# A change to a kernel

A Trainium2 kernel in raw Bass. Each change is traced through the code before it is run; then its result is given, and at the end why.

## The inputs

From the reference program:

~~~python
D_MODEL = 1024
BATCH = 1
SEQ = 256
DEPTH = 2
GRID_W = 64
CTX_LEN = 256
Q_BLOCK = 128
ROPE_THETA = 10000.0
NORM_EPS = 1e-6
GQA_HEADS = 6
GQA_KV_HEADS = 2
GQA_GROUP = GQA_HEADS // GQA_KV_HEADS
HEAD_DIM = 64
MLA_HEADS = 6
MLA_NOPE = 64
MLA_ROPE = 32
MLA_QK = MLA_NOPE + MLA_ROPE
MLA_V = 64
MLA_Q_RANK = 256
MLA_KV_RANK = 128
POOL_WINDOWS = (2, 4, 8, 16)
POOL_GROUPS = len(POOL_WINDOWS)
POOL_GROUP_DIM = 64
POOL_WIDTH = POOL_GROUPS * POOL_GROUP_DIM
MIX_WIDTH = GQA_HEADS * HEAD_DIM + MLA_HEADS * MLA_V + POOL_WIDTH
IN_SIZES = (GQA_HEADS * HEAD_DIM, GQA_KV_HEADS * HEAD_DIM, GQA_KV_HEADS * HEAD_DIM,
            MLA_Q_RANK, MLA_KV_RANK, MLA_ROPE, POOL_WIDTH)
IN_WIDTH = sum(IN_SIZES)
D_FF = 4 * D_MODEL
N_MOD = 6
A_HEADS = 8
A_HEAD_DIM = 64
A_V_DIM = 2 * A_HEAD_DIM
A_WIDTH = A_HEADS * A_V_DIM
B_HEADS = 8
B_QK_DIM = 64
B_V_DIM = 128
B_WIDTH = B_HEADS * B_V_DIM
CONV_WIDTH = 4
CHUNK = 64
EPS = 1e-6
NEG_INIT = -1e30
D_IN = sum(SPLITS)
def setup_inputs(seed=0):
    out = dict(first_inputs(seed))
    for name, value in second_inputs(seed + 1).items():
        if name != "x":
            out[name + "_2"] = value
    return out
def setup_inputs(seed=0):
    import zlib
    import numpy as np
    out = dict(_drawn_inputs(seed))
    spreads = {}
    factors = {'g_q_gqa': 8.0,
     'g_k_gqa': 8.0,
     'g_cq': 8.0,
     'g_ckv': 6.669,
     'g_q_mla': 8.0,
     'g_k_mla': 8.0,
     'ls_pool': 2.789,
     'norm_g_2': 4.148,
     'q_norm_g_2': 8.0,
     'k_norm_g_2': 8.0,
     'lambda_qk_2': 2.895,
     'attn_norm_g_2': 8.0,
     'conv_b_2': 7.731,
     'igate_b_2': 64.0,
     'mlstm_norm_g_2': 8.0}
    for name, (base, spread) in spreads.items():
        noise = np.random.default_rng([zlib.crc32(name.encode()), seed]).standard_normal(out[name].shape)
        drawn = base * np.exp(spread * noise) if base else spread * noise
        out[name] = __import__('jax').numpy.asarray(drawn.astype(out[name].dtype))
    for name, factor in factors.items():
        out[name] = (out[name] * factor).astype(out[name].dtype)
    return out
~~~

## The kernel

This version passes the check below. Parts that the changes do not touch are left out, as marked.

~~~python
import math
from contextlib import ExitStack
import numpy as np
import concourse.bass as bass
from concourse import mybir
F32 = mybir.dt.float32
F32R = mybir.dt.float32r
BF16 = mybir.dt.bfloat16
I32 = mybir.dt.int32
ALU = mybir.AluOpType
ACT = mybir.ActivationFunctionType
AX_X = mybir.AxisListType.X
P = 128
# ... lines 14 to 19 left out
DEPTH = 2
# ... lines 21 to 52 left out
RA = {"b_mod": 0, "g1": 48, "g2": 56, "ls": 64, "gq": 66, "gk": 67, "gcq": 68, "gckv": 70, "gqm": 71, "gkm": 72,
      "cctx": 73, "clat": 81}
NRA = 89
RB = {"g": 0, "gq": 8, "gk": 9, "ga": 10, "gm": 11, "cb": 12, "cw": 20, "ib": 52, "fb": 53, "lam": 54}
# ... lines 57 to 275 left out
    before = []
# ... lines 277 to 287 left out
    after = [((name, l, n), m, (b, name, 4 * n + m)) for name in AFTER for n in range(2) for m in range(4)]
    return before, mid, after
def plan_slots():
    slots = []
    for i in range(DEPTH):
        if i == 0:
            slots += [("mod", i, n) for n in MOD_ORDER]
        slots += [("win", i, n) for n in range(3)]
        if i == 0:
            slots += [("mod", i, n) for n in range(MOD_FIRST, MOD_NORM[0])]
        slots += [("wout", i, n) for n in range(2)]
        if i == 0:
            slots += [("mod", i, n) for n in MOD_NORM]
        for j, key in enumerate(mlp_slots(i)):
            slots.append(key)
            if i == 0 and j < N_LATE:
                slots.append(("mod", 1, j))
# ... lines 305 to 310 left out
def last_product(key):
    name, i, n = key
    a = ("a", i)
    if name == "mod":
# ... lines 315 to 318 left out
def program(nc, A, out):
# ... lines 320 to 323 left out
    with ExitStack() as ctx:
# ... lines 325 to 352 left out
        four = sb("four", [P, 32])
        mod = sb("mod", [P, DEPTH, 48, 2])
# ... lines 355 to 365 left out
        small = sb("small", [P, 64])
# ... lines 367 to 371 left out
        IDENT = cc("ident")
# ... lines 373 to 474 left out
        nt_ready = sem("nt_ready")
        h_ready = sem("h_ready")
# ... lines 477 to 509 left out
        dve_chain = sem("dve_chain")
# ... lines 511 to 513 left out
        def bank(key):
            return ps[:, use[key][0], :]
# ... lines 516 to 522 left out
        def drain(ins, key):
            ins.then_inc(drained[use[key][0]], 1)
# ... lines 525 to 527 left out
        def mod_row(n):
            return mod_rows[n % 4 if n not in MOD_NORM else MOD_NORM.index(n)]
# ... lines 530 to 613 left out
        for key in slots:
            if key[0] == "mod" and key[1] == 1:
# ... lines 616 to 699 left out
        def _(sp):
            sp.dma_start(IDENT, A["consts"][:, 0:P]).then_inc(ident_landed, 16)
# ... lines 702 to 705 left out
            def source(key):
                name, i, n = key
                if name == "mod":
# ... lines 709 to 724 left out
            for n, key in enumerate(slots):
# ... lines 726 to 734 left out
                src = source(key) if key[0] == "mod" else source(key).rearrange("(k p) c -> p k c", p=P)
# ... lines 736 to 740 left out
        def _(pool):
            chain = [0]
            def link(ins):
                chain[0] += 1
                ins.then_inc(pool_chain, 1)
                pool.wait_ge(pool_chain, chain[0])
# ... lines 747 to 757 left out
            def squares_summed(key, T):
                made, done = summed_at[key]
                for k in range(1, KC - 1):
# ... lines 761 to 763 left out
                    nc.gpsimd.tensor_tensor(sum_slot(0, T), sum_slot(0, T), sum_slot(k, T), ALU.add).then_inc(sq_summed, 1)
            def rope_units(tag, units, part):
                n = roped_before(tag, part)
                for name, kind, _ in units:
# ... lines 768 to 774 left out
                    nc.gpsimd.tensor_tensor(lat, lat, rs[0:parts, n % 2, :], ALU.add).then_inc(roped, 1)
                    n += 1
            for i in range(DEPTH):
# ... lines 778 to 790 left out
                if i:
                    await_drained(pool, (tag, "shifted"))
                    for c in range(2):
                        u = upad[:, c, 1, PAD:PAD + SEQ]
                        link(nc.gpsimd.tensor_scalar(u, u, small[:, 24 + c:25 + c], None, ALU.add))
                for c in range(2):
                    u = upad[:, c, s0:s1, :]
                    a, b, d = (w[:, s0:s1, :] for w in wsum)
                    link(nc.gpsimd.tensor_tensor(a[:, :, 1:PW], u[:, :, 0:PW - 1], u[:, :, 1:PW], ALU.add))
                    link(nc.gpsimd.tensor_tensor(b[:, :, 2:PW - 1], a[:, :, 1:PW - 2], a[:, :, 3:PW], ALU.add))
                    if c == 1:
                        link(nc.gpsimd.tensor_tensor(a[:, :, 4:PW - 3], b[:, :, 2:PW - 5], b[:, :, 6:PW - 1], ALU.add))
                        link(nc.gpsimd.tensor_tensor(b[:, :, 8:PW - 8], a[:, :, 4:PW - 12], a[:, :, 12:PW - 4], ALU.add))
# ... lines 804 to 817 left out
            for l in range(DEPTH):
# ... lines 819 to 821 left out
                def heads_scaled(p):
# ... lines 823 to 826 left out
                    link(nc.gpsimd.tensor_scalar(x, ms, 1.0 / P, EPS, ALU.mult, ALU.add))
                    link(nc.gpsimd.tensor_scalar(y.bitcast(I32), x.bitcast(I32), -0.5, ROOT_SEED, ALU.mult, ALU.add))
                    link(nc.gpsimd.tensor_scalar(x, x, -0.5, None, ALU.mult))
                    for _ in range(3):
                        link(nc.gpsimd.tensor_tensor(ms, y, y, ALU.mult))
                        link(nc.gpsimd.tensor_tensor(ms, ms, x, ALU.mult))
                        link(nc.gpsimd.tensor_scalar(ms, ms, 1.5, None, ALU.add))
# ... lines 834 to 851 left out
                for c in range(8):
                    await_drained(pool, (tag, "outa", c))
                    await_drained(pool, (tag, "outb", c))
                    nc.gpsimd.tensor_tensor(tgaT[:, c, :], tgaT[:, c, :], zt[:, c % 2, :], ALU.add).then_inc(u_summed, 1)
        @block.tensor
        def _(pe):
# ... lines 858 to 869 left out
            def slot(key):
                n = slot_no[key]
                pe.wait_ge(slot_landed[n % RING], landed_at[n])
                return ring[:, n % RING, :, :]
            mm = nc.tensor.matmul
            tr = nc.tensor.transpose
            def squares(key, ones, parts, T, chunks, between=None):
                b = start_bank(key)
                for j in range(chunks):
                    if between and j == chunks // 2:
                        between()
                    n = n_sq[0]
                    n_made[0] += 1
                    pe.wait_ge(sq_ready, n_made[0])
                    last = mm(b[0:parts, 0:T], ones, sq[0:parts, n % SQ, 0:T], start=(j == 0), stop=(j == chunks - 1))
                    if j < chunks - 1:
                        last.then_inc(sq_used, 1)
                    n_sq[0] += 1
                fill(last, key)
            def summed_squares(key, T):
                b = start_bank(key)
                made, done = summed_at[key]
                n_made[0] += KC
                pe.wait_ge(sq_summed, done + KC - 2)
                mm(b[:, 0:T], cc("ones"), sum_slot(0, T), start=True, stop=False)
                pe.wait_ge(sq_ready, made + KC)
                fill(mm(b[:, 0:T], cc("ones"), sum_slot(KC - 1, T), start=False, stop=True), key)
            def mean_squares(tag, name):
                parts, t0, T, dsts, _, ones, _, _ = unit_of(tag, name)
                squares((tag, name, "ms"), ones, parts, T, len(dsts))
            def rotate(tag, name):
                parts, t0, T, dsts, _, _, _, (rot, _, _) = unit_of(tag, name)
                key = (tag, name, "rot")
                b = start_bank(key)
                lat = dsts[0] if tag[0] == "b" else dsts[0][:, LAT - t0:]
                await_drained(pe, (tag, name, 0))
                fill(mm(b[0:parts, 0:SEQ], rot, lat, start=True, stop=True), key)
            def run_units(tag, units, main, tail=()):
                n, in_step = len(units), tag[0] == "b"
                for j in range(n + ROT_LAG):
                    if j < n:
                        main(units[j][0])
                    elif j - n < len(tail):
                        tail[j - n]()
                    if 0 <= j - ROT_LAG and is_roped(units[j - ROT_LAG][0]):
                        rotate(tag, units[j - ROT_LAG][0])
                    if in_step and j in (1, 2):
                        for name, _, _ in units[0:2 * (j - 1)]:
                            mean_squares(tag, name)
                    elif 0 <= j - MS_LAG < n and units[j - MS_LAG][1] == "norm":
                        mean_squares(tag, units[j - MS_LAG][0])
                    if tag == ("a", 0) and j < n and units[j][0] in MOD_UNITS:
                        mod_products(MOD_UNITS[units[j][0]], range(KC))
            def params_transposed(s):
                pe.wait_ge(rows_landed[s], 16 * sum(1 for row in param_rows() if row[0] == s))
                b = start_bank(("prm", s))
                n = NRA if s < DEPTH else NRB
                fill(tr(b[:, 0:n], prow[0:n, s, :], cc("ident", n, n)), ("prm", s))
            pe.wait_ge(ident_landed, 16)
            pe.wait_ge(ctx_landed, 16)
            for t, g in X_ORDER:
                if (t, g) == (2, 0):
                    params_transposed(0)
                    pe.wait_ge(x_landed, 16)
                b = start_bank(("x", t, g))
                for j in range(4):
                    c = 4 * g + j
                    last = tr(b[:, j * P:(j + 1) * P], x_tok[:, t, c * P:(c + 1) * P], IDENT)
                fill(last, ("x", t, g))
            def mod_products(n, ks):
                key = (("a", 0), "modrow", n)
                b = start_bank(key) if ks[0] == 0 else bank(key)
                w = slot(("mod", 0, n))
                for k in ks:
                    strip = slice(32 * (k % 4), 32 * (k % 4) + 32)
                    last = mm(b[strip, :], cwide[:, k, :], w[:, k, :], start=(k < 4), stop=(k >= 4))
                if k == KC - 1:
                    fill(last, key)
            def mod_column(n):
                key = (("a", 0), "modcol", n)
# ... lines 950 to 956 stand in the diff
                b = start_bank(key)
                pe.wait_ge(acc_ready, 2 * (j + 1))
                for m in range(4):
                    last = tr(b[:, m * P:(m + 1) * P], mod_acc[:, j % 2, s, m * P:(m + 1) * P], IDENT)
                fill(last, key)
            source = [None]
            def await_chunk(k):
                if source[0]:
                    sem_, before, step = source[0]
                    pe.wait_ge(sem_, before + step * (k + 1))
                    if k == KC - 1:
                        source[0] = None
            def split_product(n, hi, lo, T, order=tuple(range(KC))):
                key = granules[n][2]
                b = start_bank(key)
                pe.wait_ge(lo_ready, n + 1)
                w_hi, w_lo = gran_bufs[n]
                for j, k in enumerate(order):
                    await_chunk(j)
                    mm(b[:, 0:T], w_hi[:, k, :], hi(k), start=(j == 0), stop=False)
                    mm(b[:, 0:T], w_hi[:, k, :], lo(k), start=False, stop=False)
                    last = mm(b[:, 0:T], w_lo[:, k, :], hi(k), start=False, stop=(j == KC - 1))
                fill(last, key)
            def split_products_in_step(n0, hi, lo, T, third=False):
                keys = [granules[n0 + g][2] for g in range(2 + third)]
                banks = [start_bank(key) for key in keys]
                def chunk(g, k):
                    w_hi, w_lo = gran_bufs[n0 + g]
                    b = banks[g][:, 0:T]
                    mm(b, w_hi[:, k, :], hi(k), start=(k == 0), stop=False)
                    mm(b, w_hi[:, k, :], lo(k), start=False, stop=False)
                    last = mm(b, w_lo[:, k, :], hi(k), start=False, stop=(k == KC - 1))
                    if k == KC - 1:
                        fill(last, keys[g])
                pe.wait_ge(lo_ready, n0 + 2)
                for k in range(KC):
                    await_chunk(k)
                    chunk(0, k)
                    chunk(1, k)
                    if third and k == 1:
                        pe.wait_ge(lo_ready, n0 + 3)
                    if third and k % 2 and k < KC - 1:
                        chunk(2, k // 2)
                for k in range(KC // 2 - 1, KC if third else 0):
                    chunk(2, k)
            def plain_product(key, w, m, cols, src, T):
                b = start_bank(key)
                for k in range(KC):
                    await_chunk(k)
                    last = mm(b[0:cols, 0:T], w[:, k, m:m + cols], src(k), start=(k == 0), stop=(k == KC - 1))
                fill(last, key)
            h_seen = [0]
            pooled_seen = [0]
            ru = [0]
            for i in range(DEPTH):
                tag = ("a", i)
                if i == 0:
                    pe.wait_ge(const_landed, 16)
                    pe.wait_ge(silu_made, 1)
                    mod_products(MOD_ORDER[0], range(KC))
                    squares((tag, "n1"), cc("ones"), P, TOK, KC, lambda: mod_products(MOD_ORDER[1], range(KC)))
                else:
                    summed_squares((tag, "n1"), TOK)
                    w = slot(("win", i, 2))
                    for c in range(2):
                        cols = slice(MROPE + P * c, MROPE + P * (c + 1))
                        b = start_bank((tag, f"p{c}", 0))
                        for k in range(KC):
                            pe.wait_ge(ahead_made, k + 1)
                            last = mm(b[:, 0:SEQ], w[:, k, cols], ahead[:, k, :], start=(k == 0), stop=(k == KC - 1))
                        fill(last, (tag, f"p{c}", 0))
                    b = start_bank((tag, "shifted"))
                    pe.wait_ge(shift_summed, KC)
                    for c in range(2):
                        last = mm(b[:, 2 * c:2 * c + 2], shifted[:, c * P:(c + 1) * P], cc("ones", n=2), start=True, stop=True)
                    fill(last, (tag, "shifted"))
                if i == 0:
                    mod_column(MOD_ORDER[0])
                    mod_column(MOD_ORDER[1])
                    for n in MOD_ORDER[2:]:
# ... lines 1037 to 1042 left out
                def main(name):
# ... lines 1044 to 1085 left out
                    elif name[:2] == "km":
# ... lines 1087 to 1092 left out
                        fill(mm(b[MNOPE:MQK, :], four[:, :], krT[:, :], start=True, stop=True), (tag, name, 0))
# ... lines 1094 to 1107 left out
                for j in range(steps + 3):
# ... lines 1109 to 1132 left out
                    if 0 <= j - 2 < steps:
                        tiles = sets[groups[(j - 2) // 2][1]][1]
                        for u in (2 * j - 4, 2 * j - 3):
                            b = start_bank((tag, "t", u))
                            pe.wait_ge(p_ready, p_base + u + 1)
                            for t in range(tiles):
                                last = tr(b[:, t * P:(t + 1) * P], weights(u)[:, t * P:(t + 1) * P], IDENT)
# ... lines 1140 to 1197 left out
            for l in range(DEPTH):
# ... lines 1199 to 1217 left out
                for n, m in [(n, m) for n in range(2) for m in range(4)]:
# ... lines 1219 to 1221 left out
                    if (n, m) == (0, 0):
# ... lines 1223 to 1226 left out
                        fill(mm(b[:, 0:2], cc("ones", HD), small[0:HD, 16:18], start=True, stop=True), key)
                    if (n, m) == (1, 0):
# ... lines 1229 to 1231 left out
                        for t in range(2):
                            last = tr(b[:, t * P:(t + 1) * P], rstd[:, root_slot[l], t * P:(t + 1) * P], IDENT)
# ... lines 1234 to 1268 left out
                for step in range(STEPS):
                    first, others = mid_of(step)
                    u = step - 2
                    if 0 <= u < UNITS:
# ... lines 1273 to 1275 left out
                        for j in range(i + 1):
                            last = tr(b[:, j * P:(j + 1) * P], pb[:, u % 3, j * P:(j + 1) * P], IDENT)
# ... lines 1278 to 1317 left out
                    if step == 3:
# ... lines 1319 to 1321 left out
                        for q in range(2):
                            for t in range(2):
                                last = tr(b[:, 8 * (2 * q + t):8 * (2 * q + t) + 8], gates[0:8, 5 + q, t * P:(t + 1) * P],
# ... lines 1325 to 1327 left out
                    if 0 <= p < 2 * NH2 and not odd:
                        b = start_bank((tag, "oT", p))
                        pe.wait_ge(on_scaled, 4 * NH2 * l + 2 * p + 2)
                        for i in range(2):
                            last = tr(b[:, i * P:(i + 1) * P], on[:, p % 2, i, :], IDENT)
# ... lines 1333 to 1343 left out
            for t in range(2):
                for g in range(2):
                    b = start_bank(("out", t, g))
                    for j in range(4):
                        last = tr(b[:, j * P:(j + 1) * P], xT[:, 4 * g + j, LAT + t * P:LAT + (t + 1) * P], IDENT)
                    fill(last, ("out", t, g))
        @block.scalar
        def _(act):
# ... lines 1352 to 1355 left out
            def link(ins):
                chain[0] += 1
                ins.then_inc(act_chain, 1)
                act.wait_ge(act_chain, chain[0])
# ... lines 1360 to 1371 left out
            def reciprocal_root(key, parts, T, width):
# ... lines 1373 to 1377 left out
                link(act_fn(r, bank(key)[0:parts, 0:T], ACT.Ln, bias=epsc[0:parts, 0:1], scale=1.0 / width))
# ... lines 1379 to 1402 left out
            def shift_hi(i, s0):
                act.wait_ge(modB_made, i + 1)
                for k in range(KC):
                    nts[0] += 1
                    act.wait_ge(nt_ready, nts[0])
                    for s in range(s0, 2):
                        last = act_fn(h_hi[:, k, s * SEQ:(s + 1) * SEQ], nt[:, k % 2, s * SEQ:(s + 1) * SEQ],
                                      ACT.Identity, bias=mod[:, i, 24 + k, s:s + 1])
                    last.then_inc(h_hi_ready, 1)
            def shift(made, count, i, which, s0, t0):
                act.wait_ge(made, count)
                for k in range(KC):
# ... lines 1415 to 1418 left out
                    for s in range(s0, 2):
                        act_fn(hT[:, k, s * SEQ:(s + 1) * SEQ], nt[:, k % 2, s * SEQ:(s + 1) * SEQ], ACT.Identity,
                               bias=mod[:, i, which + k, s:s + 1]).then_inc(h_ready, 1)
# ... lines 1422 to 1424 left out
            def late_reduced(j, s):
                key = (("a", 0), "late", j, s)
                await_bank(act, key)
                for m in range(4):
                    last = act_fn(pb[:, 0, m * P:(m + 1) * P], bank(key)[:, m * P:(m + 1) * P], ACT.Copy,
                                  accum_out=mod[:, 1, 4 * j + m, s:s + 1])
                drain(last, key)
# ... lines 1432 to 1435 left out
            def mod_row_copied(n):
                key = (("a", 0), "modrow", n)
                await_bank(act, key)
                drain(act_fn(mod_row(n), bank(key)[:, :], ACT.Copy), key)
            def run_units(tag, units):
                n = len(units)
                for j in range(n + MS_LAG):
                    if j < n:
# ... lines 1444 to 1451 left out
                        elif name == "v":
                            await_bank(act, (tag, name, 0))
                            drain(act_fn(v_tok[:, :, :], bank((tag, name, 0))[:, :].rearrange("p (t c) -> p t c", t=4),
                                         ACT.Copy), (tag, name, 0))
                        elif name == "kr":
                            await_bank(act, (tag, name, 0))
                            drain(act_fn(krT[:, :], bank((tag, name, 0))[:, :], ACT.Copy), (tag, name, 0))
                        elif name in ("p0", "p1"):
# ... lines 1460 to 1463 left out
                            drain(act_fn(upad[:, int(name[1]), s0:2, PAD:PAD + SEQ],
                                         bank((tag, name, 0))[:, 0:(2 - s0) * SEQ].rearrange("p (s t) -> p s t", t=SEQ),
                                         ACT.Copy), (tag, name, 0))
                        elif name[:2] == "vm":
                            await_bank(act, (tag, name, 0))
                            drain(act_fn(vm_tok[:, int(name[2:]), :], bank((tag, name, 0))[:, 0:MH * MV], ACT.Copy),
# ... lines 1470 to 1474 left out
            for i in range(DEPTH):
# ... lines 1476 to 1493 left out
                if i:
                    await_bank(act, (tag, "shifted"))
                    drain(act_fn(small[:, 24:26], bank((tag, "shifted"))[:, 0:4:2], ACT.Copy), (tag, "shifted"))
# ... lines 1497 to 1510 left out
                for j in range(steps + 2):
                    if j >= 2:
# ... lines 1513 to 1516 left out
                        for e in range(2):
                            key = (tag, "t", 2 * j - 4 + e)
                            await_bank(act, key)
                            drain(act_fn(weights_T(g, e)[:, 0:tiles, qt * P:(qt + 1) * P],
                                         bank(key)[:, 0:tiles * P].rearrange("p (j q) -> p j q", j=tiles), ACT.Copy), key)
                    if j < steps:
                        keys = sets[groups[j // 2][1]][1] * P
                        for u in (2 * j, 2 * j + 1):
# ... lines 1525 to 1528 left out
                            drain(act_fn(weights(u)[:, 0:keys], bank((tag, "s", u))[:, 0:keys], ACT.Exp, bias=st[:, 2:3],
# ... lines 1530 to 1557 left out
                for g in range(g0, g1):
# ... lines 1559 to 1570 left out
                    if key[1] == "up":
# ... lines 1572 to 1577 left out
                        drain(act_fn(f, bank(key)[:, 0:TOK - t0], ACT.Relu), key)
# ... lines 1579 to 1585 left out
            for l in range(DEPTH):
# ... lines 1587 to 1593 left out
                drain(act_fn(small[:, 0:2], bank((tag, "lam"))[:, 0:2], ACT.Exp), (tag, "lam"))
# ... lines 1595 to 1603 left out
                drain(act_fn(small[:, 20:22], roots, ACT.Copy), (tag, "roots"))
                await_drained(act, (tag, "roots"))
                for n in range(4):
# ... lines 1607 to 1609 left out
                    drain(act_fn(av_tok[:, t, half * 512:(half + 1) * 512], bank(key)[:, :], ACT.Copy,
                                 scale=small[:, 20 + t:21 + t]), key)
# ... lines 1612 to 1616 left out
                def tokens_copy(name, dst):
                    for n in range(4):
# ... lines 1619 to 1624 left out
                        drain(act_fn(dst[:, t, half * 512:(half + 1) * 512], bank((tag, name, n))[:, :], ACT.Copy),
# ... lines 1626 to 1631 left out
                act_fn(gates[0:8, 2, :], gates[0:8, 2, :], ACT.Ln, bias=epsc[0:8, 1:2]).then_inc(gln_ready, 1)
# ... lines 1633 to 1639 left out
                def projected(name, c):
# ... lines 1641 to 1643 left out
                    if name == "bqk":
# ... lines 1645 to 1647 left out
                        drain(act_fn(mqkT[:, c, :], bank(key)[:, 0:SEQ], ACT.Identity,
                                     scale=gain(DEPTH + l, RB["cw"] + 8 * (TAPS - 1) + c),
                                     bias=gain(DEPTH + l, RB["cb"] + c)), key)
                    elif name in ("az", "bz"):
                        tanh_of((name, c), bank(key)[:, 0:SEQ], 0.5)
                    else:
                        dst = {"bo": gbzT, "ga": tgaT, "gb": tgbT}[name]
                        drain(act_fn(dst[:, c, :], bank(key)[:, 0:SEQ], ACT.Tanh, scale=0.5), key)
# ... lines 1656 to 1662 left out
                for step in range(STEPS):
                    first, others = mid_of(step)
                    u = step - 2
                    if 0 <= u < UNITS:
# ... lines 1667 to 1670 left out
                        drain(act_fn(pT[:, p % 2, 0:i + 1, i * P:(i + 1) * P],
# ... lines 1672 to 1674 left out
                    if 0 <= p < 2 * NH2 and not odd:
# ... lines 1676 to 1685 left out
                        drain(act_fn(on[:, p % 2, :, :], bank(key)[:, 0:SEQ].rearrange("p (i f) -> p i f", i=2), ACT.Copy), key)
                    if step < UNITS:
# ... lines 1688 to 1693 left out
                        if p < NH2:
                            act.wait_ge(nmax_ready, exps + l * 2 * NH2 + u + 1)
                            for r in range(2):
                                key = (tag, "sw"[r], u)
                                drain(act_fn(pb[:, u % 3, r * SEQ:r * SEQ + keys], bank(key)[:, 0:keys], ACT.Exp,
                                             bias=st[:, 2 + r:3 + r], accum_out=st[:, 4 + r:5 + r]), key)
                        else:
# ... lines 1701 to 1704 left out
                            drain(act_fn(pb[:, u % 3, SEQ:SEQ + keys], bank(key)[:, 0:keys], ACT.Exp,
                                         bias=gcol[:, i, h:h + 1]), key)
                    for name, c in first:
                        projected(name, c)
                    if step == 3:
# ... lines 1710 to 1712 left out
                        drain(act_fn(gcol[:, 2:4, :], bank(key)[:, 16:32].rearrange("p (a h) -> p a h", a=2), ACT.Exp), key)
# ... lines 1714 to 1720 left out
                    hi_to(split_by((tag, name, c)))
                    if name == "outb" and c >= 1:
                        u_rounded(c - 1)
                    if name == "outb" and c == 7:
                        u_rounded(c)
                    if name == "wo" and c > 0 and l < DEPTH - 1:
                        square_summed((("b", l + 1), "n1"), c - 1, (tag, "wo", c - 1), LAT)
                        gained(l + 1, c - 1)
                        if c >= 5:
                            hi_to(first_gran["b", l + 1] + min(c - 4, 2))
        @block.vector
        def _(dve):
            chain = [0]
            n_r = [0]
            V = nc.vector
            def link(ins):
                chain[0] += 1
                ins.then_inc(dve_chain, 1)
                dve.wait_ge(dve_chain, chain[0])
            V.memset(epsc[:, 0:1], EPS).then_inc(dve_chain, 1)
            V.memset(epsc[:, 1:2], 1.0).then_inc(dve_chain, 1)
            chain[0] += 2
            def params_copied(s):
                key = ("prm", s)
                await_bank(dve, key)
                n = NRA if s < DEPTH else NRB
                drain(V.tensor_copy(prm[:, s, 0:n], bank(key)[:, 0:n]), key)
                await_drained(dve, key)
            link(V.memset(cwide[:, :, :], 0.0))
            dve.wait_ge(ident_landed, 16)
            link(V.tensor_reduce(four[:, :], IDENT.rearrange("p (g c) -> p c g", g=4), AX_X, ALU.add))
            V.tensor_copy(ident_bf[:, :], IDENT).then_inc(consts_made, 1)
            for t, g in X_ORDER:
                if (t, g) == (2, 0):
                    params_copied(0)
                if (t, g) == (2, 1):
                    cols = prm[:, 0, RA["cctx"]:RA["clat"] + KC].rearrange("p (a k) -> p a k", a=2)
                    dve.wait_ge(silu_tanh, 1)
                    link(V.scalar_tensor_tensor(csilu[:, :, :], ctanh[:, :, :], 1.0, cols, ALU.add, ALU.mult))
                    link(V.tensor_scalar(csilu[:, :, :], csilu[:, :, :], 0.5, None, ALU.mult))
                    V.tensor_copy(cwide[:, :, 0:2], csilu[:, :, :].rearrange("p s k -> p k s")).then_inc(silu_made, 1)
                key = ("x", t, g)
                await_bank(dve, key)
                drain(V.tensor_copy(xT[:, 4 * g:4 * g + 4, t * P:(t + 1) * P],
                                    bank(key)[:, :].rearrange("p (c t) -> p c t", c=4)), key)
            def params_scaled(s):
                if s < DEPTH:
                    factors = ((RA["g1"], 2 * KC, D), (RA["gq"], 1, HD ** 1.5), (RA["gk"], 1, HD), (RA["gcq"], 2, QR),
                               (RA["gckv"], 1, KVR), (RA["gqm"], 1, MQK ** 1.5), (RA["gkm"], 1, MQK))
                    factors = [(row, n, -0.5 / width) for row, n, width in factors]
                else:
                    factors = [(RB["cb"], 40, 0.5), (RB["g"], KC, -0.5 / D), (RB["gq"], 1, -0.5 * HD ** -1.5),
                               (RB["gk"], 1, -0.5 / HD), (RB["ga"], 1, 0.5 * (1.0 - lambda_init(s - DEPTH))),
                               (RB["gm"], 1, 0.25)]
                for row, n, f in factors:
                    link(V.tensor_scalar(prm[:, s, row:row + n], prm[:, s, row:row + n], f, None, ALU.mult))
            angle, sines, turns = pb[:, 0, 0:SEQ], pb[:, 1, :], pb[:, 0, SEQ:2 * SEQ]
            def angles_made():
                dve.wait_ge(pos_landed, 16)
                link(V.tensor_copy(posf, posi))
                dve.wait_ge(const_landed, 16)
                link(V.tensor_scalar(angle, posf, cc("invf"), None, ALU.mult))
            def angles_reduced(w):
                quarter, add = ((0.0, 0.0), (0.25, math.pi / 2))[w]
                r = sines[:, w * SEQ:(w + 1) * SEQ]
                link(V.tensor_scalar(turns, angle, 0.5 / math.pi, quarter, ALU.mult, ALU.add))
                link(V.tensor_scalar(turns, turns, 1.5 * 2 ** 23, 1.5 * 2 ** 23, ALU.add, ALU.subtract))
                src = angle
                for part in two_pi_parts():
                    link(V.scalar_tensor_tensor(r, turns, -part, src, ALU.mult, ALU.add))
                    src = r
                if w:
                    link(V.tensor_scalar(r, r, add, None, ALU.add))
                V.tensor_scalar(r, r, SIN_LIMIT, -SIN_LIMIT, ALU.min, ALU.max).then_inc(tables_reduced, 1)
            def mod_row_copied(n):
                key = (("a", 0), "modrow", n)
                await_bank(dve, key)
                drain(V.tensor_copy(mod_row(n), bank(key)[:, :]), key)
            def mod_biased(i, j0, j1, key):
                key = (("a", 0),) + key
# ... lines 1801 to 1809 stand in the diff
                                       ALU.mult).then_inc(made, 1)
                dve.wait_ge(made, i + 1)
            def late_partial(j, q):
                n = slot_no[("mod", 1, j)]
                dve.wait_ge(slot_landed[n % RING], landed_at[n])
                if j >= 2 and q == 0:
                    await_acc_free(dve, j - 2)
                for k in (2 * q, 2 * q + 1):
                    for s in range(2):
                        acc, w, c = mod_acc[:, j % 2, s, :], ring[:, n % RING, k, :], csilu[:, s, k:k + 1]
                        if k == 0:
                            ins = V.tensor_scalar(acc, w, c, None, ALU.mult)
                        else:
                            dve.wait_ge(dve_chain, chain[0] if k == KC - 1 and s or k % 2 == 0 else chain[0] - 1)
                            ins = V.scalar_tensor_tensor(acc, w, c, acc, ALU.mult, ALU.add)
                        if k < KC - 1:
                            ins.then_inc(dve_chain, 1)
                            chain[0] += 1
                        else:
                            ins.then_inc(acc_ready, 1)
                if q == 3:
                    dve.wait_ge(acc_ready, 2 * (j + 1))
                    dve.nop().then_inc(late_used, 2)
            def newton(key, parts, T, width):
                n = n_r[0]
                dve.wait_ge(rstd_ready, n + 1)
                n_r[0] += 1
                r, r2 = rstd[0:parts, n % 2, 0:T], nt[0:parts, n % 2, 0:T]
                drain(V.scalar_tensor_tensor(r2, bank(key)[0:parts, 0:T], width * EPS, r2, ALU.add, ALU.mult), key)
                await_drained(dve, key)
                link(V.scalar_tensor_tensor(r, r2, 3.0 * width, r, ALU.subtract, ALU.mult))
                return n
            hs = [0]
            nts = [0]
            n_lo = [0]
            n_hid = [0]
            h_his = [0]
            def lo_to(n):
                for g in range(n_lo[0], n):
                    dve.wait_ge(hi_ready, g + 1)
                    raw, hi, lo = split_views(g)
                    V.tensor_tensor(lo, raw, hi.bitcast(F32), ALU.subtract).then_inc(lo_ready, 1)
                n_lo[0] = max(n_lo[0], n)
            def h_rest(i, k, s0):
                h_his[0] += 1
                dve.wait_ge(h_hi_ready, h_his[0])
                for s in range(s0, 2):
                    cols = slice(s * SEQ, (s + 1) * SEQ)
                    last = V.scalar_tensor_tensor(h_lo[:, k, cols], nt[:, k % 2, cols], mod[:, i, 24 + k, s:s + 1],
                                                  h_hi[:, k, cols].bitcast(F32), ALU.add, ALU.subtract)
                last.then_inc(h_ready, 1)
            def shift_made(k):
                if k in (0, 2):
                    mod_row_copied(k // 2)
                if k in (2, 4):
                    n = k // 2 - 1
                    mod_biased(0, 4 * n, 4 * n + 4, ("modcol", n))
            def modulated_norm(i, which, s0, shifts=False):
                t0 = s0 * SEQ
                n = newton((("a", i), "n2" if which else "n1"), P, TOK - t0, D)
                for k in range(KC):
                    if shifts:
                        shift_made(k)
                    if which and k >= 2:
                        h_rest(i, k - 2, s0)
                    if nts[0] >= 2:
                        dve.wait_ge(h_ready, nt_free[nts[0] - 2])
                    for s in range(s0, 2):
                        last = V.scalar_tensor_tensor(nt[:, k % 2, s * SEQ:(s + 1) * SEQ], xT[:, k, s * SEQ:(s + 1) * SEQ],
                                                      amod[:, i, which, k, s:s + 1],
                                                      rstd[:, n % 2, s * SEQ - t0:(s + 1) * SEQ - t0], ALU.mult, ALU.mult)
                    last.then_inc(nt_ready, 1)
                    nts[0] += 1
                    hs[0] += 1 if which else 2
                    nt_free.append(hs[0])
                if which:
                    for k in (KC - 2, KC - 1):
                        h_rest(i, k, s0)
                return n
            nt_free = []
            n_rot = [0]
            def shift_products(k0, k1):
                n = slot_no["win", 1, 2]
                dve.wait_ge(slot_landed[n % RING], landed_at[n])
                for k in range(k0, k1):
                    w, c = ring[:, n % RING, k, MROPE:MROPE + 2 * P], mod[:, 1, k, 1:2]
                    if k == 0:
                        V.tensor_scalar(shifted, w, c, None, ALU.mult).then_inc(shift_summed, 1)
                    else:
                        dve.wait_ge(shift_summed, k)
                        V.scalar_tensor_tensor(shifted, w, c, shifted, ALU.mult, ALU.add).then_inc(shift_summed, 1)
            def apply_norm(tag, name):
                parts, t0, T, dsts, gains, _, width, _ = unit_of(tag, name)
                n = newton((tag, name, "ms"), parts, T, width)
                for c, (dst, g) in enumerate(zip(dsts, gains)):
                    key = (tag, name, c)
                    await_bank(dve, key)
                    drain(V.scalar_tensor_tensor(dst, bank(key)[0:parts, 0:T], g, rstd[0:parts, n % 2, 0:T], ALU.mult,
                                                 ALU.mult), key)
            def sine_product(tag, name):
# ... lines 1910 to 1915 left out
                drain(V.tensor_tensor(rs[0:parts, n % 2, :], bank(key)[0:parts, 0:SEQ], sin[0:parts, :], ALU.mult), key)
# ... lines 1917 to 1932 left out
            def residual(key, m, i, gate, s0):
                await_bank(dve, key)
                t0 = s0 * SEQ
                for s in range(s0, 2):
                    cols = slice(s * SEQ, (s + 1) * SEQ)
                    last = V.scalar_tensor_tensor(xT[:, m, cols], bank(key)[:, s * SEQ - t0:(s + 1) * SEQ - t0],
                                                  mod[:, i, gate + m, s:s + 1], xT[:, m, cols], ALU.mult, ALU.add)
                drain(last, key)
# ... lines 1941 to 1956 left out
            for i in range(DEPTH):
# ... lines 1958 to 1971 left out
                if i:
                    dve.wait_ge(padded, i + 1)
                    for c in range(2):
                        key = (tag, f"p{c}", 0)
                        await_bank(dve, key)
                        drain(V.tensor_tensor(upad[:, c, 1, PAD:PAD + SEQ], bank(key)[:, 0:SEQ], rstd[:, root % 2, LAT:TOK],
# ... lines 1978 to 1983 left out
                for j in range(steps + 3):
                    if j < steps:
                        keys = sets[groups[j // 2][1]][1] * P
                        for u in (2 * j, 2 * j + 1):
                            st = stat[:, 8 * (u % 8):8 * (u % 8) + 8]
                            await_bank(dve, (tag, "s", u))
                            V.tensor_reduce(st[:, 2:3], bank((tag, "s", u))[:, 0:keys], AX_X, ALU.max, negate=True)\
# ... lines 1991 to 2008 left out
                    if 0 <= c < 2:
# ... lines 2010 to 2012 left out
                        drain(V.tensor_scalar(mixT[:, 6 + c, cols], bank(key)[:, cols], gain(i, RA["ls"] + c), None,
                                              ALU.mult), key)
                    g, odd = divmod(j - 4, 2)
                    if 0 <= g < len(groups) and not odd:
# ... lines 2017 to 2026 left out
                        drain(last, key)
# ... lines 2028 to 2051 left out
                for g in range(g0, g1):
# ... lines 2053 to 2075 left out
                    if i == 0 and (j, q) == (N_LATE + 1, 0):
                        bias = prm[:, 1, RA["b_mod"]:RA["b_mod"] + 48].unsqueeze(2).to_broadcast([P, 48, 2])
                        await_drained(dve, (tag, "late", N_LATE - 1, 1))
                        link(V.tensor_tensor(mod[:, 1, :, :], mod[:, 1, :, :], bias, ALU.add))
# ... lines 2080 to 2082 left out
            for l in range(DEPTH):
                tag = ("b", l)
                s = DEPTH + l
                V.tensor_tensor(small[0:HD, 16:18], prm[0:HD, s, RB["lam"]:RB["lam"] + 4:2],
# ... lines 2087 to 2107 left out
                link(V.tensor_tensor(small[:, 2:3], small[:, 1:2], small[:, 0:1], ALU.subtract))
                link(V.tensor_scalar(small[:, 2:3], small[:, 2:3], -lambda_init(l), None, ALU.add))
# ... lines 2110 to 2114 left out
                link(V.tensor_scalar(G(0), bank(key)[0:8, 0:SEQ], gain(s, RB["ib"], 8), None, ALU.add))
                drain(V.tensor_scalar(G(1), bank(key)[0:8, SEQ:2 * SEQ], gain(s, RB["fb"], 8), None, ALU.add), key)
# ... lines 2117 to 2122 left out
                def gates_scanned():
                    dve.wait_ge(gln_ready, l + 1)
                    link(V.tensor_tensor(G(3), G(3), G(2), ALU.subtract))
                    link(V.tensor_tensor_scan(G(7), G(3), G(8), 0.0, ALU.add, ALU.add))
# ... lines 2127 to 2132 left out
                def convolved(c):
                    z = mqkT[:, c, :]
                    tap = lambda j: gain(s, RB["cw"] + 8 * j + c)
                    for j in range(TAPS - 1):
                        last = V.scalar_tensor_tensor(z, convb[:, c % 2, j:j + SEQ], tap(j), z, ALU.mult, ALU.add)
# ... lines 2138 to 2140 left out
                def silu(c):
# ... lines 2142 to 2144 left out
                    V.scalar_tensor_tensor(z, x, 1.0, z, ALU.add, ALU.mult).then_inc(th_used, 1)
                late = [None]
                def projected(name, c):
# ... lines 2148 to 2152 left out
                    elif name in ("az", "bz"):
# ... lines 2154 to 2157 left out
                        drain(V.scalar_tensor_tensor(dst, x, 1.0, bank(key)[:, 0:SEQ], ALU.add, ALU.mult), key)
                        if name == "bz":
                            await_drained(dve, key)
                            V.scalar_tensor_tensor(gbzT[:, c, :], gbzT[:, c, :], 1.0, x, ALU.add, ALU.mult)\
# ... lines 2162 to 2165 left out
                def gate(p):
# ... lines 2167 to 2174 left out
                    drain(V.scalar_tensor_tensor(ot[:, p % 2, :], bank(key)[:, 0:SEQ], gain(s, g),
# ... lines 2176 to 2179 left out
                for step in range(STEPS):
# ... lines 2181 to 2185 left out
                    if p < NH2:
# ... lines 2187 to 2189 left out
                        V.tensor_reduce(st[:, 2:4], scores, AX_X, ALU.max, negate=True).then_inc(nmax_ready, 1)
# ... lines 2191 to 2195 left out
                    if 2 * NH2 <= u < UNITS:
                        await_bank(dve, key)
                        await_drained(dve, (tag, "w", u))
                        drain(V.scalar_tensor_tensor(a, bank(key)[:, 0:keys], HD ** -0.5, w, ALU.mult, ALU.mult,
# ... lines 2200 to 2206 left out
                    if u < 2 * NH2:
# ... lines 2208 to 2210 left out
                        link(V.scalar_tensor_tensor(st[:, 5:6], st[:, 4:5], st[:, 7:8], small[:, 2:3], ALU.mult, ALU.mult))
                        V.scalar_tensor_tensor(a, w, st[:, 5:6], a, ALU.mult, ALU.add).then_inc(p_ready, 1)
# ... lines 2213 to 2217 left out
                for c in range(8):
# ... lines 2219 to 2221 left out
                    drain(V.scalar_tensor_tensor(tgaT[:, c, :], tgaT[:, c, :], 1.0, bank(key)[:, 0:SEQ], ALU.add, ALU.mult),
# ... lines 2223 to 2227 left out
                for c in range(8):
# ... lines 2229 to 2234 left out
                    drain(V.scalar_tensor_tensor(zt[:, c % 2, :], tgbT[:, c, :], 1.0, bank(key)[:, 0:SEQ], ALU.add,
# ... lines 2236 to 2240 left out
                for c in range(8):
# ... lines 2242 to 2244 left out
                    drain(V.scalar_tensor_tensor(xT[:, c, LAT:TOK], bank(key)[:, 0:SEQ], 0.5, xT[:, c, LAT:TOK], ALU.mult,
                                                 ALU.add), key)
# ... lines 2247 to 2275 left out
~~~

## The check

Each version is built for the chip and then run in the instruction-level simulator with its race detector on. The run must end, and the outputs must be finite and agree with the reference within bounds. A version can fail by a data race, a semaphore race, a deadlock, NaN or inf, wrong values, a read of memory that it has not written, or a refusal by the build. The simulator fills memory that was never written with NaN and refuses most reads of bytes that still belong to an earlier tile.

## Change 1, to the kernel above

~~~diff
--- before.py
+++ after.py
@@ -950,7 +950,7 @@
                 b = start_bank(key)
                 await_drained(pe, (("a", 0), "modrow", n))
                 for m in range(4):
-                    last = mm(b[:, 2 * m:2 * m + 2], mod_row(n)[:, m * P:(m + 1) * P], four[:, 0:2], start=True, stop=True)
+                    last = tr(b[:, m * P:(m + 1) * P], mod_row(n)[:, m * P:(m + 1) * P], IDENT)
                 fill(last, key)
             def late_transposed(j, s):
                 key = (("a", 0), "late", j, s)
@@ -1801,9 +1801,10 @@
                 await_bank(dve, key)
                 n = j1 - j0
                 bias = prm[:, i, RA["b_mod"] + j0:RA["b_mod"] + j1].unsqueeze(2).to_broadcast([P, n, 2])
-                drain(V.tensor_tensor(mod[:, i, j0:j1, :], bank(key)[:, 0:2 * n].rearrange("p (j s) -> p j s", s=2), bias,
-                                      ALU.add), key)
+                strips = bank(key).rearrange("p (j g c) -> p j c g", j=n, g=4)[:, :, 0:2, :]
+                drain(V.tensor_reduce(mod[:, i, j0:j1, :], strips, AX_X, ALU.add), key)
                 await_drained(dve, key)
+                link(V.tensor_tensor(mod[:, i, j0:j1, :], mod[:, i, j0:j1, :], bias, ALU.add))
             def mod_scaled(i, scale_at, g_row, which, made):
                 g = prm[:, i, g_row:g_row + KC].unsqueeze(2).to_broadcast([P, KC, 2])
                 V.scalar_tensor_tensor(amod[:, i, which, :, :], mod[:, i, scale_at:scale_at + KC, :], 1.0, g, ALU.add,
~~~

### Trace

1. Hunk 1, `mod_column`: one bank and one `fill` as before. Four [128,2] matmuls against `four` (columns 0:8) become four transposes against `IDENT`, covering columns 0:512. Hunk 2, `mod_biased`: the draining instruction becomes a `tensor_reduce` of a strided bank view into `mod[:, i, j0:j1, :]`. After `await_drained`, a linked `tensor_tensor` adds `bias` in place in `mod`, incrementing `dve_chain`.

2. Do the values agree? `four` is `IDENT.rearrange("p (g c) -> p c g", g=4)` summed over g, so four[p,s] is 1 for p = 32g+s. The old product gave the sum over g of row 32g+s. The transpose puts row p of block m at column 128m+p. With n = 4 the view splits 512 as j=4, g=4, c=32, so j=m and column 32g+c is partition 32g+c. Slice `0:2` keeps s = 0,1 and X sums g = 0..3. The output [128,4,2] matches. Same sum.

3. Are all transposed rows written and finite? `mod_products` writes strips of 32 partitions for k%4 = 0..3, with `start=(k < 4)`, using all 32 columns of `cwide`, which was zeroed by `memset`. `mod_row_copied` copies `bank(key)[:, :]` whole. All 128 partitions by 512 columns hold finite data; PE awaits that drain before the transposes.

4. Bank space and legality: 4×128 fp32 = 2048 bytes, exactly one 2 KiB bank. Each transpose has the same form as `late_transposed`'s. The reduce has one PSUM input and an SBUF output, which VectorE may do; the add has both inputs in SBUF. The dtype of `mod_rows` is declared in a left-out line.

5. Does the DVE add see the reduce's result? `drain(...)` increments on the reduce and `await_drained(dve, key)` waits before the add; `link` then waits for the add itself. Later `chain[0]` values count it. On DVE alone the order is sound.

6. Which signal tells ScalarE that `mod` is complete? `mod_scaled` increments `made` on a later DVE instruction, so rows covered by `made` are safe. But `shift_made` runs inside `modulated_norm`: k=0 calls `mod_row_copied(0)`; k=2 calls `mod_row_copied(1)`, then `mod_biased(0, 0, 4, ("modcol", 0))`; k=4 does columns 4:8. These are the shift rows, which `shift` reads as `bias=mod[:, i, which + k, s:s + 1]`; norm two uses 24+k, so norm one has `which` 0. They arrive after the norm has begun.

7. By hand for k=0: DVE emits `nt_ready`=1 and 2 for k=0,1 before `mod_biased(0, 0, 4, ...)`. At k=2, after it, `nts[0] >= 2` makes DVE wait on `h_ready` >= `nt_free[0]` = 2. That is ScalarE's two `shift` activations at k=0 (s=0,1), which read mod[:,0,0,:]. ScalarE must therefore start them before `nt_ready` reaches 3, yet after the column is written.

8. What could release ScalarE there in the old code? Between the old write of `mod` and DVE's wait on `h_ready`, the only increment DVE issued after that write's start was the write's own `drain`. `nt_ready` 1 and 2 are too early, 3 is too late. The extra lines of `shift` (1415-1418) are left out, but in a kernel that passes, the needed order can come only from the drained count of modcol 0.

9. With the change, that count rises when the reduce ends. The add, reading and rewriting mod[:,0,0:4,:], is issued only after DVE sees the same count. Its completion goes to `dve_chain`, a signal that did not exist at this point and that no changed ScalarE line awaits. ScalarE and DVE are both released by one increment: ScalarE reads mod[:,0,0,0:1] while DVE writes it. The Trainium overview skill says the engines run in parallel and are ordered only through semaphores. Nothing orders the pair, so it is a read/write race in SBUF, and possibly an unbiased shift as well.

10. The second group: `mod_biased(0, 4, 8, ...)` at k=4 precedes DVE's `nt_ready`=5, and the add is linked before that. ScalarE's k=4 read needs that value, so this group closes.

11. Weighing: the arithmetic, bank size and DVE ordering hold. The fault is the drain moved ahead of the last write to `mod`, met in the first norm of layer 0 on every schedule, since the unordered pair exists regardless of timing. A value error could follow, but the race detector should report the unordered accesses first. Forecast: a data race on `mod`.

Verdict before the run: it fails with a data race (chance of passing: 7 in 100).

### Result

The version failed with a data race.

~~~text
RaceCondition: Single-core race (core 0)
READ(mod_64) without proper synchronization with prior op WRITE(mod_64) which is DVE instruction #59, but this READ is only synchronized with DVE instructions through #58.
Prior Instruction I-18621 : DVE TensorTensor wait:S[bank6_drained]>=4 out=[dt.float32@mod_64_set:[[192, 128], [1, 8]]] in=[dt.float32@mod_64_set:[[192, 128], [1, 8]], dt.float32@prm_57_set:[[512, 128], [1, 4], [0, 2]]] op=AluOpType.add  update:S[dve_chain]++1
Current Instruction I-14340 : ACT Activation wait:S[nt_ready]>=1 out=[dt.float32@hT_51_set:[[4096, 128], [1, 256]]] in=[dt.float32@nt_68_set:[[1024, 128], [1, 256]], dt.float32@mod_64_set:[[192, 128], [1, 1]], 1, 0] func=ActivationFunctionType.Identity  update:S[h_ready]++1
~~~

## Trying a fix

Step 9 found this fault. The prior write is the TensorTensor add, DVE #59, which updates only `dve_chain`; the ACT Activation reading `mod_64` is synchronized through #58, the draining reduce. The drain must be raised by the add, with the reduce completed before it.

~~~diff
--- before.py
+++ after.py
@@ -1803,7 +1803,7 @@
                 bias = prm[:, i, RA["b_mod"] + j0:RA["b_mod"] + j1].unsqueeze(2).to_broadcast([P, n, 2])
                 strips = bank(key).rearrange("p (j g c) -> p j c g", j=n, g=4)[:, :, 0:2, :]
-                drain(V.tensor_reduce(mod[:, i, j0:j1, :], strips, AX_X, ALU.add), key)
+                link(V.tensor_reduce(mod[:, i, j0:j1, :], strips, AX_X, ALU.add))
+                drain(V.tensor_tensor(mod[:, i, j0:j1, :], mod[:, i, j0:j1, :], bias, ALU.add), key)
                 await_drained(dve, key)
-                link(V.tensor_tensor(mod[:, i, j0:j1, :], mod[:, i, j0:j1, :], bias, ALU.add))
             def mod_scaled(i, scale_at, g_row, which, made):
                 g = prm[:, i, g_row:g_row + KC].unsqueeze(2).to_broadcast([P, KC, 2])
~~~

The reduce is linked, so its bank read and its write to `mod` are complete before the add starts. The add then raises the drained count, which again follows the last write to `mod`, for ScalarE and DVE alike. Each call still makes one chain increment and one drain, so no count moves. The remaining risk is a second fault the race hid, such as a left-out caller whose group is not four columns; that is unlikely. Chance of passing: 91 in 100.

The patched version passed the check.

The passing run confirms that the order is closed and that the transposes and strip sums give correct values; the patched version was not run on a chip. The patch cures the fault and keeps the whole change, but the bank is now released after the add, not after the reduce. "The drain must be raised by the add" is too narrow: a ScalarE wait on the add's completion would also do. The forecast's group size was a guess at left-out callers.

## Why change 1 failed

The deciding rule is the Trainium overview skill's: engines run in parallel, and only semaphores order them. Before the change, one `tensor_tensor` both drained the bank and made the last write of `mod`, so the drained count covered the finished column. The lines in which ScalarE comes to wait for this count, directly or through another engine, are left out. The message supports that order, since it has the READ synchronized through #58, the instruction before the add, and so does the passing run, in which the add raises that count. A chip would be exposed too: ACT could take a shift without its bias (not run).

The trace in hindsight. Steps 7 to 9 decided it. Step 9 has one false phrase: `dve_chain` as "a signal that did not exist at this point". That semaphore is used from the two `epsc` memsets onward; only this increment is new, and the conclusion stands. Step 8 rested on inference about left-out `shift` lines, and step 6's "norm one has `which` 0" on left-out calls; the message fits both. Step 10's closing holds: the second group's add is linked before the fifth `nt_ready`. The failing run does not show it passing the checker. The value argument of steps 2 and 3 is borne out by the patched version, which keeps the transposes and strips and passes.

To carry over. When one instruction that both releases a bank and finishes a buffer is split in two, check whether another engine uses that release as its sign that the buffer is complete; if it does, keep the increment on the buffer's last write or give that engine another wait that covers it.
